# A change to a kernel

A Trainium2 kernel in raw Bass. Each change is traced through the code before it is run; then its result is given, and at the end why.

## The inputs

From the reference program:

~~~python
D_MODEL = 1024
BATCH = 1
SEQ = 256
DEPTH = 2
CTX_LEN = 256
GRID_W = 64
N_EVEN = (DEPTH + 1) // 2
N_ODD = DEPTH // 2
N_MOD = 9
D_FF = 2816
EPS = 1e-6
DA_HEADS = 4
DA_HD = 64
DA_VD = 2 * DA_HD
ML_HEADS = 4
ML_QK = 64
ML_V = 128
ML_CONV = 3
GLA_HEADS = 4
GLA_K = 128
GLA_V = 256
GLA_RANK = 16
GLA_TAU = 16.0
CHUNK = 64
Q_BLOCK = 128
ROPE_BASE = 10000.0
ROPE_AXIS = DA_HD // 2
EVEN_SPLITS = (DA_HEADS * 2 * DA_HD, DA_HEADS * 2 * DA_HD, DA_HEADS * DA_VD,
               2 * ML_HEADS * ML_QK, ML_HEADS * ML_V, ML_HEADS * ML_V, 4 * ML_HEADS)
EVEN_IN = sum(EVEN_SPLITS)
ODD_SPLITS = (GLA_HEADS * GLA_K, GLA_HEADS * GLA_K, GLA_HEADS * GLA_V, GLA_HEADS * GLA_V, 2 * GLA_RANK)
ODD_IN = sum(ODD_SPLITS)
_first_inputs = first_inputs
_narrow_inputs = first_inputs
N_MIXERS = 3
ROPE_THETA = 10000.0
LN_EPS = 1e-5
RMS_EPS = 1e-6
D_FF_2 = 4 * D_MODEL
MLA_HEADS = 8
MLA_Q_RANK = 512
MLA_KV_RANK = 256
MLA_NOPE = 128
MLA_ROPE = 64
MLA_V = 128
NA_HEADS = 16
def setup_inputs(seed=0):
    out = dict(first_inputs(seed))
    for name, value in second_inputs(seed + 1).items():
        if name != "x":
            out[name + "_2"] = value
    return out
def setup_inputs(seed=0):
    import zlib
    import numpy as np
    out = dict(_drawn_inputs(seed))
    spreads = {}
    factors = {'mlstm_conv_b': 3.464,
     'mlstm_norm_g': 3.177,
     'mla_q_norm_2': 8.0,
     'mla_kv_norm_2': 8.0,
     'na_b_qkv_2': 8.0,
     'na_rpb_2': 8.0}
    for name, (base, spread) in spreads.items():
        noise = np.random.default_rng([zlib.crc32(name.encode()), seed]).standard_normal(out[name].shape)
        drawn = base * np.exp(spread * noise) if base else spread * noise
        out[name] = jnp.asarray(drawn.astype(out[name].dtype))
    for name, factor in factors.items():
        out[name] = (out[name] * factor).astype(out[name].dtype)
    return out
~~~

## The kernel

This version passes the check below. Parts that the changes do not touch are left out, as marked.

~~~python
import math
from contextlib import ExitStack
import numpy as np
import concourse.bass as bass
from concourse import mybir
from concourse.alu_op_type import AluOpType as ALU
F32 = mybir.dt.float32
F32R = mybir.dt.float32r
BF16 = mybir.dt.bfloat16
ACT = mybir.ActivationFunctionType
AX = mybir.AxisListType
P = 128
D = 1024
DT = D // P
NC_TOK = 256
NX_TOK = 256
T = NC_TOK + NX_TOK
# ... lines 18 to 28 left out
RMS_EPS, LN_EPS = 1e-6, 1e-5
# ... lines 30 to 32 left out
CTX, LAT = slice(0, NC_TOK), slice(NC_TOK, T)
# ... lines 34 to 36 left out
    parts, at, n = [], {}, 0
# ... lines 38 to 42 left out
        at[name] = (n, n + a.shape[1])
# ... lines 44 to 76 left out
    at, n = {}, 0
    for name, w in SMALL:
        at[name] = (n, n + w)
# ... lines 80 to 110 left out
    n_up, out, at, done = len(up) // len(down), [], 0, 0
# ... lines 112 to 188 left out
CTX_PART, LAT_PART, BOTH = 0, 1, 2
COLS = (CTX, LAT, slice(0, T))
STREAMS_OF = ((0,), (1,), (0, 1))
# ... lines 192 to 200 left out
NORMS = {
# ... lines 202 to 209 left out
PLAIN = {
    "p00": ("final", (0, 1), 144, 0, 1),
    "p01": ("ln00", (0, 1), 144, 3, 4),
# ... lines 213 to 218 stand in the diff
GATES = {
    "ffn00": (0, 2, 0.5), "even_out": (0, 5, 1.0), "ffn01": (0, 8, 0.5),
# ... lines 221 to 224 left out
EVEN_Q, EVEN_K, EVEN_GATES, EVEN_MQK, EVEN_OP, EVEN_V, EVEN_WT = 0, 4, 8, 9, 13, 17, (25, 29)
EVEN_ML_Y = (33, 34, EVEN_MQK, EVEN_MQK + 2)
# ... lines 227 to 316 left out
class Ring:
    def __init__(self, first, n):
        self.first, self.n, self.i = first, n, -1
    def next(self):
        self.i = (self.i + 1) % self.n
        return self.first + self.i
def part_done(p, *slabs):
    return [("done", s) for s in slabs if p != CTX_PART]
def up_pieces(f, h, p, ring):
    if FFN[f][0] == "swiglu":
        a, b = ring.next(), ring.next()
        s = up_slab(f, h, 0)
        yield [("up", f, h, 0, p, a), ("silu", f, h, p, a), *part_done(p, s)]
        yield [("up", f, h, 1, p, b), ("mult", f, h, p, b), ("hidden", f, h, p), ("hidden_low", f, h, p), *part_done(p, s + 1)]
# ... lines 331 to 343 stand in the diff
    body = []
    for c, n in enumerate(sizes):
        for h in range(ups_at(f, c), ups_at(f, c + 1)):
            if h >= head // per:
                body += up_pieces(f, h, p, ring)
        last = c == len(sizes) - 1
# ... lines 350 to 357 stand in the diff
    over, at = len(body) - 6 - len(lead), 0
    for i, piece in enumerate(body):
# ... lines 360 to 372 left out
def out_piece(name, k, half, p, ring):
    bank = ring.next()
    halves = OUT_HALVES.get(name)
# ... lines 376 to 382 stand in the diff
    return body, [[out_piece(name, k, 0, part, ring) for k in range(DT - tail, DT)] for part in (0, 1)]
# ... lines 384 to 388 left out
    bank = ring.next()
    return [("fm", name, j, p, bank), ("fm_copy", name, j, p, bank), *part_done(p, fm_slab(name, j))]
def fm_pieces(name, ring, head=0):
# ... lines 392 to 394 left out
def tm_pieces(name, ring, only=None):
# ... lines 396 to 409 left out
        bank = ring.next()
        banks = (None, bank) if t else (bank, None)
        for at in range(0, k_slabs, n):
            yield [(kind, name, g, half, i, first + i, banks) for kind in ("tm", "tm_copy") for i in range(at, at + n)] + [
                ("done", first + i) for i in range(at, at + n) if tt == TT - 1]
def in_groups(steps, sizes):
    steps, out = list(steps), []
    for n in sizes:
        out.append(steps[:n])
        steps = steps[n:]
    return out + [steps]
def ada_norm_groups(tag, p):
    tiles = [(name, tag, k, p) for name, k in skewed(DT, ("scaled", None, "put_low"))]
    first, *rest = in_groups(tiles, (4, 5))
    return [[("sum", tag, p), ("mean", tag, p)], [("rstd_spread", tag, p)] * by_token(tag) + first, *rest]
# ... lines 425 to 432 stand in the diff
def beside(units, pieces):
# ... lines 434 to 446 left out
    ring = Ring(0, 6)
# ... lines 448 to 450 left out
    ring = Ring(4, 2)
# ... lines 452 to 461 left out
    for j, at in enumerate((12, 13, 17)):
# ... lines 463 to 474 left out
    for i, steps in enumerate(turns(4, (("spread", "ml"), ("even_norm", "ml")))):
# ... lines 476 to 495 left out
def odd_steps():
    ring = Ring(0, 6)
# ... lines 498 to 501 left out
    ring = Ring(4, 2)
# ... lines 503 to 505 left out
    steps = [step for hd in range(4) for step in gla_steps(hd)]
# ... lines 507 to 519 left out
        bank = ring.next()
# ... lines 521 to 523 left out
        bank = ring.next()
# ... lines 525 to 535 left out
def both(*pieces):
    return [step for piece in pieces for step in piece]
def mla_steps(down, ring):
    square, add = (lambda tag, k: ("small_square", tag, k)), (lambda tag, k: ("small_sum", tag, k))
# ... lines 540 to 559 left out
    ring = Ring(4, 2)
# ... lines 561 to 567 left out
    ring = Ring(4, 2)
# ... lines 569 to 577 left out
def order():
    ring = Ring(0, 6)
    head, body, (tail_c, tail_l) = ffn_pieces("ffn00", ring, 4, 6)
# ... lines 581 to 601 left out
    yield from weave([[("split", s)] for s in range(1, SLOTS - LAG)], tiles)
# ... lines 603 to 616 left out
    ring = Ring(0, 6)
# ... lines 618 to 622 left out
    head, body, (tail_c, tail_l) = ffn_pieces("ffn01", ring, 4, 6)
# ... lines 624 to 631 left out
    head, body, (tail_c, tail_l) = ffn_pieces("ffn10", ring, 4, 6)
# ... lines 633 to 649 left out
    ring = Ring(0, 6)
# ... lines 651 to 653 left out
    _, body, _ = ffn_pieces("ffn11", ring, 0, 0)
    yield from flat(body[:6])
    yield "scales", "p00"
    yield from weave(body[6:], in_groups(plain_tiles("p00", 0), [1] * 15))
    head, body = fm_pieces("mla_down", ring, 5)
    yield from weave(head[0][:1], [[("sum", "final", 1), ("mean", "final", 1)], [("rstd_spread", "final", 1), ("final_norm",)], plain_tiles("p00", 1)])
    yield from flat(head[0][1:])
# ... lines 661 to 667 stand in the diff
    yield from flat(tail_c)
    yield from weave(tail_l, layer_and_plain_groups("ln00", "p01", 0))
    head, body, (tail_c, tail_l) = ffn_pieces("mlp0", ring, 5, 6)
# ... lines 671 to 678 left out
    head, body = fm_pieces("na_k", ring, 5)
# ... lines 680 to 683 left out
    yield from flat(head[1])
    yield from flat(body)
# ... lines 686 to 692 stand in the diff
    yield "gates", "mlp1"
    _, body, _ = ffn_pieces("mlp1", ring, 0, 0)
    yield from flat(body)
# ... lines 696 to 711 left out
        self.sem, self.value, self.at = sem, 0, {}
SIGNALS = (
    "inputs", *(f"raw{i}" for i in range(SLOTS)), "cond", "cond_col", *(f"{n}{i}" for n in ("ada", "ada_first") for i in range(ADA_SLOTS)), "ml_masks",
    "gla_gate", "ctx2", "na_bv", "rpb0", "rpb1", "stored",
    "gemm", "summed", "swapped", "gates_turned", "scored", "turned", "weighed", "squares_added", "g_spread",
# ... lines 717 to 723 stand in the diff
    "even_scaled", "even_normed", "swish", "decay_act", "decay_dve", "decay_pool", "factor_act", "factor_dve",
    "factor_pool", "keys_copy", "inner_masked", "state_dve", "gla_copy", "gla_scaled", "gla_normed", "mla_scaled",
# ... lines 726 to 734 left out
        self.m, self.do, self.passed = m, engine, {}
    def wait_ge(self, name, key):
        if self.m.counting:
            return
        signal = self.m.signals[name]
        value = signal.at[key]
        if self.passed.get(name, 0) < value:
            self.passed[name] = value
            self.do.wait_ge(signal.sem, value)
    def mark(self, name, *keys, step=1):
        signal = self.m.signals[name]
        signal.value += step
        if self.m.counting:
            for key in keys:
                signal.at[key] = signal.value
        return signal.sem, step
class Model:
    def __init__(self, nc, stack, w, out):
# ... lines 753 to 756 left out
        sb = self.sb
# ... lines 758 to 760 left out
        self.hh = sb("h_high", (P, DT, T), F32R)
        self.hl = sb("h_low", (P, DT, T), F32R)
        self.mods = sb("mods", (P, 240, 2))
# ... lines 764 to 770 stand in the diff
        self.cols = [sb(f"cols{i}", (P, 8)) for i in range(6)]
        with ExitStack() as own:
            self.low = [sb(f"split_low{i}", (P, SLAB), F32R, own=own) for i in range(SLOTS)]
# ... lines 774 to 776 left out
        self.acc = self.temp[5]
        self.squares = [sb(f"square{i}", (P, T)) for i in range(2)]
        self.ada_col = sb("ada_col", (P, 12, 2))
        self.cond_col = sb("cond_col", (P, 2 * DT))
        self.bank = [stack.enter_context(nc.psum_tensor(f"bank{i}", [P, 512], F32)) for i in range(8)]
        self.ada, self.cond, self.hidden, self.hidden_low, self.big = {}, {}, {}, {}, {}
# ... lines 783 to 809 left out
    def sb(self, name, shape, dtype=F32, own=None):
        return (own or self.stack).enter_context(self.nc.sbuf_tensor(f"sb_{name}", list(shape), dtype))
    def C(self, name, rows=P):
        a, b = self.c_at[name]
        return self.const[0:rows, a:b]
    def S(self, name, j=0, n=None):
# ... lines 816 to 837 left out
def wait_for_x(lane, src, k, p):
    if src == "inputs":
        lane.wait_ge("inputs", "all")
    elif src == "final" and p == LAT_PART:
        lane.wait_ge("x_final", k)
    elif src == "final":
        lane.wait_ge("ctx2", "all")
    elif src in LAYER_NORMS:
        lane.wait_ge("ln_out", (src, k, p))
    else:
        lane.wait_ge("x_new", (src, k, p))
def wait_for_h_free(lane, tag, p, k):
    n, last = H_LAST_FIRST.get(tag, (0, None))
# ... lines 851 to 853 left out
    for part in STREAMS_OF[p]:
        if tag in H_LAST:
            lane.wait_ge("gemm", H_LAST[tag][part])
def sync_program(m, sp):
    do, w = sp.do, m.w
# ... lines 859 to 870 left out
    def cond_col():
        do.dma_start(m.cond_col[:, :], w["cond_col"]).then_inc(*sp.mark("cond_col", "all", step=16))
    def ada(n):
# ... lines 874 to 905 left out
    work = {"inputs": inputs, "fetch": fetch, "cond": cond, "cond_col": cond_col, "ada": ada, "ada_block": ada, "ml_masks": ml_masks, "gla_gate": gla_gate,
# ... lines 907 to 914 left out
def load_ada(m, lane, n):
    f, i = ada_stage(n), ada_slot(n)
    at = ADA_FIRST.index(n) if n in ADA_FIRST else n
    if at >= ADA_SLOTS:
        before = (ADA_FIRST[at - ADA_SLOTS] if at - ADA_SLOTS < len(ADA_FIRST) else at - ADA_SLOTS)
        lane.wait_ge("ada_block" if before < BLOCKS else "ada_dot", before)
    if f in REGION:
        lane.wait_ge(*REGION[f])
    lane.do.dma_start(m.ada[f][i][:, :], m.w["ada"][n, :, :]).then_inc(*lane.mark(ada_signal(n), n, step=16))
def pool_program(m, pool):
    do = pool.do
    def ada(n):
        if n % 2 == 0 and n >= 24:
            load_ada(m, pool, n)
    def add_up(kind, tag, k, p, new, other):
        acc = m.acc[:, COLS[p]]
        if k == 0:
            return
        if k > 1:
            pool.wait_ge("added", (kind, tag, k - 1, p))
# ... lines 935 to 947 stand in the diff
        do.tensor_tensor(x, x, m.C("cos"), ALU.mult).then_inc(*pool.mark("rope_cos", (which, j)))
        pool.wait_ge("rope_sin", (which, j))
        pool.wait_ge("rope_cos", (which, j))
        do.tensor_tensor(x, x, tmp, ALU.add).then_inc(*pool.mark("roped", (which, j)))
# ... lines 952 to 968 left out
    def gla_decay3(hd):
        la, cum, incl, excl = gla_tiles(m, 1)
        pool.wait_ge("decay_dve", ("rest", hd, 1))
        do.tensor_tensor(excl, excl, la, ALU.add).then_inc(*pool.mark("decay_pool", hd))
    def gla_factors(hd):
        for d in range(2):
            for p in range(2):
                kd = gla_kd(m, hd, d, p)
                pool.wait_ge("factor_act", ("kd", hd, d, p))
                do.tensor_tensor(kd, kd, m.big["odd"][:, ODD_K + hd, COLS[p]], ALU.mult).then_inc(*pool.mark("factor_pool", (hd, d)))
    def plain(tag, k, p):
        if p not in PLAIN[tag][1]:
# ... lines 981 to 987 stand in the diff
        if name in work:
            work[name](*args)
def rope_temp(m, which, j):
    if which == "even":
        return m.squares[j % 2][:, COLS[j // 2 % 2]]
    return m.temp[j + 1 if which == "mla_q" else 0][:, 0:NX_TOK]
def stat_of(m, tag, p):
    if by_token(tag):
        return m.stat[:, 2 * p:2 * p + 2]
    return m.rstd[:, :] if tag == "n00" else m.rstd[:, COLS[p]]
def by_token(tag):
    return tag in NORMS and tag != "n00" or tag in LAYER_NORMS
def wait_for_fm(lane, name):
    lane.wait_ge("fm_act", name)
    if len(FM[name][0]) > 1:
        lane.wait_ge("fm_dve", name)
# ... lines 1004 to 1012 left out
def scalar_program(m, act):
    do, identity = act.do, ACT.Identity
    squares_busy = [None, None]
    def split(s):
        act.wait_ge(f"raw{s % SLOTS}", s)
        do.activation(m.high[s % SLOTS][:, :], m.raw[s % SLOTS][:, :], identity).then_inc(*act.mark("split_high", s))
    def cond_silu(f):
        act.wait_ge("cond", f)
        do.activation(m.cond[f][:, :, :], m.cond[f][:, :, :], ACT.Silu).then_inc(*act.mark("cond_silu", f))
    def cond_col():
        act.wait_ge("cond_col", "all")
        do.activation(m.cond_col[:, :], m.cond_col[:, :], ACT.Silu).then_inc(*act.mark("cond_silu", "columns"))
    def squared(tag, k, p):
        if k >= 2:
            act.wait_ge("added", ("square", tag, max(k - 2, 1), p))
        do.activation(m.squares[k % 2][:, COLS[p]], m.x[:, k, COLS[p]], ACT.Square).then_inc(*act.mark("squared", (tag, k, p)))
    def first_square(tag, k):
        wait_for_x(act, NORMS[tag][0], k, 1)
        if k >= 2:
            act.wait_ge("summed", ("first", k - 2))
        do.activation(m.squares[k % 2][:, :], m.x[:, k, :], ACT.Square).then_inc(*act.mark("squared", (tag, k, BOTH)))
# ... lines 1034 to 1043 stand in the diff
        do.activation(m.squares[i][:, 0:n], src, ACT.Square).then_inc(*act.mark("squared", key))
        squares_busy[i] = busy
    def small_square(tag, k):
        src = sums_tile(m, tag, k)
        wait_for_tile(act, "mla_down", k + (3 if tag == "mla_q" else 1))
        square_of(k % 2, src, src.shape[-1], (tag, k), ("summed", (tag, k)))
    def mean(tag, p):
        rstd = stat_of(m, tag, p)
        act.wait_ge("mean", (tag, p))
        do.activation(rstd, rstd, ACT.Sqrt).then_inc(*act.mark("root", (tag, p)))
# ... lines 1054 to 1059 left out
    def plain(tag, k, p):
        src, _, first, shift, scale = PLAIN[tag]
        wait_for_x(act, src, k, p)
# ... lines 1063 to 1065 left out
        do.activation(m.temp[k % 5][:, COLS[p]], m.x[:, k, COLS[p]], identity, scale=m.scales[:, k, p:p + 1],
                      bias=m.mods[:, first + shift * DT + k, p:p + 1]).then_inc(*act.mark("plain", (tag, k, p)))
# ... lines 1068 to 1070 left out
    def plain_put(tag, k, p):
        act.wait_ge("plain", (tag, k, p))
        put_high(tag, k, p, m.temp[k % 5][:, COLS[p]])
    def layer_norm(tag, p):
# ... lines 1075 to 1080 left out
    def first_of(f, h, p, bank, func, name):
        src = m.bank[bank][:, :] if p == BOTH else m.bank[bank][:, 0:NC_TOK]
# ... lines 1083 to 1088 left out
    def relu(f, h, p, bank):
        first_of(f, h, p, bank, ACT.Relu, "relu")
    def hidden(f, h, p):
        i, before = h % n_hidden(f), h - n_hidden(f)
# ... lines 1093 to 1097 left out
    def fm(name, j, p, bank):
        if fm_signal(name, j) == "fm_dve":
            return
        stage = stage_of(name)
# ... lines 1102 to 1104 left out
        src = m.bank[bank][:, :] if p == BOTH else m.bank[bank][:, 0:NC_TOK]
# ... lines 1106 to 1109 left out
        stage, (first, _, k_slabs, _) = stage_of(name), TM[name]
# ... lines 1111 to 1139 left out
        do.activation(y, x, identity, scale=m.S("conv_w", 4 + j, 1), bias=m.S("conv_b", j, 1)).then_inc(*act.mark("conv_act", j))
# ... lines 1141 to 1167 left out
        at = EVEN_WT[hd % 2]
# ... lines 1169 to 1172 left out
    def weigh(kind, hd):
# ... lines 1174 to 1180 left out
        stage, tile, bank = {"da": ("even", EVEN_Q + hd, 6), "ml": ("even", EVEN_ML_Y[hd % 4], 6),
# ... lines 1182 to 1273 left out
        first, at = (MLA_QC, 0) if tag == "mla_q" else (MLA_KC, 4)
# ... lines 1275 to 1300 left out
    def mla_turn(u):
# ... lines 1302 to 1304 left out
            act.wait_ge("h_low", ("mla_c", 5))
# ... lines 1306 to 1312 stand in the diff
            "da_turn": lambda u: even_turn("da", u), "ml_turn": lambda u: even_turn("ml", u), "weigh": weigh,
# ... lines 1314 to 1342 left out
def vector_program(m, dve):
    do = dve.do
    last_low = [None]
    def split(s):
# ... lines 1347 to 1350 left out
    def ada(n):
# ... lines 1352 to 1364 left out
    def mods(first, n):
        dve.wait_ge("inputs", "all")
        b = m.S("ada_b", first, n).rearrange("p (t o) -> p t o", o=1).broadcast_to([P, n, 2])
        if first == 0:
            dve.wait_ge("ada_block", n - 1)
            src = m.bank[5][:, 0:2 * n].rearrange("p (t o) -> p t o", o=2)
        else:
            dve.wait_ge("ada_dot", first + n - 1)
            src = m.ada_col[:, 0:n, :]
        do.tensor_tensor(m.mods[:, first:first + n, :], src, b, ALU.add).then_inc(*dve.mark("mods", first))
    def scales(tag):
        if tag in NORMS:
            first, shift, scale, gain = NORMS[tag][2:]
        else:
            first, shift, scale = PLAIN[tag][2:]
        sc = m.mods[:, first + scale * DT:first + (scale + 1) * DT, :]
        dve.wait_ge("mods", mods_key(first + scale * DT, DT))
        if tag in BEFORE_SCALES:
            dve.wait_ge("plain", (BEFORE_SCALES[tag], DT - 1, LAT_PART))
        if tag in PLAIN:
            do.tensor_scalar(m.scales[:, :, :], sc, 1.0, None, ALU.add).then_inc(*dve.mark("scales", tag))
        else:
            gb = m.S("norm_g", gain, DT).rearrange("p (t o) -> p t o", o=1).broadcast_to([P, DT, 2])
            do.scalar_tensor_tensor(m.scales[:, :, :], sc, 1.0, gb, ALU.add, ALU.mult).then_inc(*dve.mark("scales", tag))
    def gates(f):
        first, gate, factor = GATES[f]
        src = m.mods[:, first + gate * DT:first + (gate + 1) * DT, :]
# ... lines 1392 to 1398 stand in the diff
        if by_token(tag) or tag == "n00":
            src = m.bank[6 + p][:, NC_TOK:NC_TOK + 2] if by_token(tag) else m.bank[6][:, :]
            dve.wait_ge("summed", (tag, p))
        else:
            src = m.bank[sums_bank(tag)][:, 0:T if p == BOTH else NX_TOK]
            dve.wait_ge("summed", (tag, tiles - 1))
        do.tensor_scalar(rstd, src, 1.0 / dim, eps, ALU.mult, ALU.add).then_inc(*dve.mark("mean", (tag, p)))
        if tag != "n00":
            reciprocal(tag, p)
    def reciprocal(tag, p):
        rstd = stat_of(m, tag, p)
        dve.wait_ge("root", (tag, p))
        do.reciprocal(rstd, rstd).then_inc(*dve.mark("rstd", (tag, p)))
    def scaled(tag, k, p):
        if by_token(tag):
            dve.wait_ge("rstd_spread", (tag, p))
        else:
            dve.wait_ge("rstd", (tag, BOTH))
# ... lines 1417 to 1422 left out
    def put_low(tag, k, p):
        first, shift = NORMS[tag][2:4]
        dve.wait_ge("h_high", (tag, k, p))
        do.scalar_tensor_tensor(m.hl[:, k, COLS[p]], m.temp[k % 5][:, COLS[p]], m.mods[:, first + shift * DT + k, p:p + 1],
                                m.hh[:, k, COLS[p]].bitcast(F32), ALU.add, ALU.subtract).then_inc(
            *dve.mark("h_low", (tag, k, p), (tag, k)))
        last_low[0] = tag, k, p
    def low_of(tag, k, p, src):
        dve.wait_ge("h_high", (tag, k, p))
        do.tensor_tensor(m.hl[:, k, COLS[p]], src, m.hh[:, k, COLS[p]].bitcast(F32), ALU.subtract).then_inc(
            *dve.mark("h_low", (tag, k, p), (tag, k)))
# ... lines 1434 to 1450 stand in the diff
        temp = m.temp[h % 2][:, COLS[p]]
        src = m.bank[bank][:, :] if p == BOTH else m.bank[bank][:, 0:NC_TOK]
        dve.wait_ge("silu", (f, h, p))
        dve.wait_ge("gemm", ("up", f, h, 1, p))
        do.tensor_tensor(temp, temp, src, ALU.mult).then_inc(*dve.mark("hidden_raw", (f, h, p)))
    def relu(f, h, p, bank):
        temp = m.temp[h % 2][:, COLS[p]]
        src = m.bank[bank][:, :] if p == BOTH else m.bank[bank][:, 0:NC_TOK]
        dve.wait_ge("relu", (f, h, p))
        do.tensor_tensor(temp, temp, src, ALU.mult).then_inc(*dve.mark("relu_squared", (f, h, p)))
    def hidden_low(f, h, p):
        i, cols = h % n_hidden(f), m.hidden_cols(f, p)
        dve.wait_ge("hidden_high", (f, h, p))
        do.tensor_tensor(m.hidden_low[f][i][:, cols], m.temp[h % 2][:, COLS[p]], m.hidden[f][i][:, cols].bitcast(F32),
                         ALU.subtract).then_inc(*dve.mark("hidden_low", (f, h, p), (f, h)))
    def add(stage, piece, k, p, bank):
        dve.wait_ge("gemm", ("x", *piece, p))
        dve.wait_ge("gates", stage)
        for s in STREAMS_OF[p]:
            x = m.x[:, k, COLS[s]]
            if stage in X_SCALED:
                dve.wait_ge("x_scaled", (X_SCALED[stage], k, s))
            do.scalar_tensor_tensor(x, m.bank[bank][:, bank_cols(p, s)], m.gates[:, k, s:s + 1], x, ALU.mult, ALU.add).then_inc(
                *dve.mark("x_new", ("x", *piece, p), (stage, k, s), (stage, k)))
    def fm(name, j, p, bank):
        if fm_signal(name, j) == "fm_act":
            return
        stage, src = stage_of(name), m.bank[bank][:, :] if p == BOTH else m.bank[bank][:, 0:NC_TOK]
# ... lines 1479 to 1486 left out
            do.tensor_scalar(dst, src, HD ** -0.5, None, ALU.mult).then_inc(*dve.mark("fm_dve", (name, j, p), (name, j), name))
        else:
            do.tensor_copy(dst, src).then_inc(*dve.mark("fm_dve", (name, j, p), (name, j), name))
    def tm(name, g, half, i, s, banks):
        stage, (first, _, k_slabs, _) = stage_of(name), TM[name]
# ... lines 1492 to 1502 left out
                do.tensor_tensor(dst, bank[:, :], m.bv[:, cols], ALU.add).then_inc(*dve.mark("tm_dve", (name, g, tt)))
            elif t == 0:
                dve.wait_ge("gemm", ("tm", name, g, tt))
                do.tensor_copy(dst, bank[:, :]).then_inc(*dve.mark("tm_dve", (name, g, tt)))
# ... lines 1507 to 1637 left out
        gain, bank = (m.neg_lam[:, 1:2], j % 3) if kind == "da" else (m.S("ml_norm_g", j, 1), 6)
# ... lines 1639 to 1708 left out
        first, at, gain = (MLA_QC, 0, "q_norm") if tag == "mla_q" else (MLA_KC, 4, "kv_norm")
# ... lines 1710 to 1734 left out
        at = (2 - 2 * (u % 2)) * GRID_W
# ... lines 1736 to 1742 left out
    def pair_normalise(kind, u, n):
        col = m.cols[u % 6]
        dve.wait_ge("exped", (kind, u, 1))
        do.reciprocal(col[:, 4:6], col[:, 2:4]).then_inc(*dve.mark("recip", (kind, u)))
# ... lines 1747 to 1761 left out
    def final_norm():
        dve.wait_ge("rstd_spread", ("final", LAT_PART))
        for k in range(DT):
            x = m.x[:, k, LAT]
# ... lines 1766 to 1772 stand in the diff
            "even_norm": even_norm, "gla_decay1": gla_decay1, "gla_decay2": gla_decay2, "gla_decay3": gla_decay3,
            "gla_factors": gla_factors, "gla_scores": gla_scores, "gla_state": gla_state, "gla_chunk": gla_chunk,
# ... lines 1775 to 1785 left out
def tensor_program(m, pe):
    do = pe.do
    read = {}
    def free(bank):
        if bank in read:
            pe.wait_ge(*read[bank])
    def products(out, terms, start=True, stop=True):
        for j, (wait, ah, al, bh, bl) in enumerate(terms):
# ... lines 1794 to 1802 left out
    def h_product(bank, tag, s, p):
        free(bank)
        pe.wait_ge("split_low", s)
        return products(m.bank[bank][:, 0:T if p == BOTH else NC_TOK], [
            (("h_low", (tag, k, p) if p in H_PARTS.get(tag, (0, 1)) else (tag, k)), *columns_of(s % SLOTS, k), *m.h_term(k, p)) for k in range(DT)])
    def rstd_spread(tag, p):
        pe.wait_ge("rstd", (tag, p))
        for j in range(NC_TOK // P):
            last = do.matmul(m.bank[6 + p][:, j * P:(j + 1) * P], m.stat[:, 2 * p + j:2 * p + j + 1].broadcast_to([P, P]), m.C("ident"),
                             start=True, stop=True)
        last.then_inc(*pe.mark("rstd_spread", (tag, p)))
        read[6 + p] = ("x_final", DT - 1) if tag == "final" else ("scaled" if tag in NORMS else "ln_scaled", (tag, DT - 1, p))
    def ada_block(n):
        tile = m.ada["ffn00"][ada_slot(n)]
        pe.wait_ge(ada_signal(n), n)
        pe.wait_ge("cond_silu", "columns")
# ... lines 1819 to 1821 left out
        last.then_inc(*pe.mark("ada_block", n))
        read[5] = "mods", 0
    def first_square(tag, k):
        pe.wait_ge("inputs", "all")
        pe.wait_ge("squared", (tag, k, BOTH))
        do.matmul(m.bank[6][:, :], m.C("ones"), m.squares[k % 2][:, :], start=k == 0, stop=k == DT - 1).then_inc(
            *pe.mark("summed", ("first", k), (tag, BOTH)))
        read[6] = "mean", (tag, BOTH)
    def sum_of_squares(tag, p):
        pe.wait_ge("added", ("square", tag, DT - 1, p))
        free(6 + p)
        for j in range(NC_TOK // P):
            last = do.matmul(m.bank[6 + p][:, NC_TOK + j:NC_TOK + j + 1], m.acc[:, COLS[p]][:, j * P:(j + 1) * P], m.C("ones")[:, 0:1],
# ... lines 1835 to 1846 stand in the diff
        if k == 0:
            free(bank)
        pe.wait_ge("squared", (tag, k))
        do.matmul(m.bank[bank][:, 0:n], m.C("ones"), m.squares[k % 2][:, 0:n], start=k == 0, stop=k == tiles - 1).then_inc(
            *pe.mark("summed", (tag, k)))
        read[bank] = "mean", (tag, p)
    def up(f, h, ab, p, bank):
        s = up_slab(f, h, ab)
        h_product(bank, H_OF[f], s, p).then_inc(*pe.mark("gemm", ("up", f, h, ab, p), s))
        read[bank] = ("relu_squared" if n_up(f) == 1 else "hidden_raw" if ab else "silu"), (f, h, p)
    def down(f, c, k, p, bank):
# ... lines 1858 to 1873 left out
        read[bank] = "x_new", ("x", f, c, k, p)
    def fm(name, j, p, bank):
        s = fm_slab(name, j)
        h_product(bank, H_OF[name], s, p).then_inc(*pe.mark("gemm", ("fm", name, j, p), s))
        read[bank] = fm_signal(name, j), (name, j, p)
# ... lines 1879 to 1893 left out
        read[bank] = "x_new", ("x", name, k, half, p)
    def tm(name, g, half, i, s, banks):
        stage, (_, first, k_slabs, _) = stage_of(name), TM[name]
# ... lines 1897 to 1929 left out
        read[7] = "fcol", "copy"
# ... lines 1931 to 1940 left out
        read[bank] = "rope_sin", (which, j)
# ... lines 1942 to 1956 left out
        read[bank] = "turn_copy", (kind, u)
# ... lines 1958 to 1988 left out
        read[6] = "weigh_copy", ("na", 2 * pair + 1)
    def weigh(kind, hd):
# ... lines 1991 to 1996 left out
        stage, first, col, wt, bank = {
# ... lines 1998 to 2000 left out
        vals, at = m.vals(stage, first), wt[hd % 2]
# ... lines 2002 to 2006 left out
        read[bank] = "weigh_copy", (kind, hd)
# ... lines 2008 to 2013 left out
        read[7] = "even_mean", kind
# ... lines 2015 to 2030 left out
        read[2] = "ml_weighted", u
    def spread(kind, j):
        bank = j % 3 if kind == "da" else 6
# ... lines 2034 to 2037 left out
        read[bank] = "even_scaled", (kind, j)
# ... lines 2039 to 2077 left out
        return do.matmul(out, a, b, start=start, stop=True, skip_group_check=True)
# ... lines 2079 to 2090 left out
        at = [n, N_CHUNKS - 1 - n]
# ... lines 2092 to 2117 left out
        read[bank] = "uq_out", 2 * i + t
# ... lines 2119 to 2124 left out
        read[bank] = "uk_out", 4 * i + t
# ... lines 2126 to 2141 left out
    def na_scores(u):
# ... lines 2143 to 2145 left out
        for c in range(2):
            free((2 * u + c) % 3)
        for c in range(2):
            bank, rows = (2 * u + c) % 3, slice(HD * c, HD * c + HD)
# ... lines 2150 to 2156 stand in the diff
            "gla_scores": gla_scores, "gla_state": gla_state, "gla_inner": gla_inner, "gla_sum": gla_sum, "gla_chunk": gla_chunk,
            "uq": uq, "uk": uk, "mla_scores": mla_scores, "na_scores": na_scores}
# ... lines 2159 to 2187 left out
~~~

## The check

Each version is built for the chip and then run in the instruction-level simulator with its race detector on. The run must end, and the outputs must be finite and agree with the reference within bounds. A version can fail by a data race, a semaphore race, a deadlock, NaN or inf, wrong values, a read of memory that it has not written, or a refusal by the build. The simulator fills memory that was never written with NaN and refuses most reads of bytes that still belong to an earlier tile.

## Change 1, to the kernel above

~~~diff
--- before.py
+++ after.py
@@ -213,6 +213,7 @@
     "p10": ("ln01", (1,), 192, 0, 1),
     "p11": ("ln10", (1,), 192, 3, 4),
 }
+NEAR, LESS_BANK = 4, 5
 LAYER_NORMS = {"ln00": ("mla_out", 0, 0), "ln01": ("mlp0", 0, 1), "ln10": ("na_out", 1, 0), "ln11": ("mlp1", 1, 1)}
 NORM_AFTER = {"ffn00": "n01", "even_out": "n02", "ffn01": "n10", "ffn10": "n11", "odd_out": "n12", "ffn11": "final",
               "mla_out": "ln00", "mlp0": "ln01", "na_out": "ln10", "mlp1": "ln11"}
@@ -331,13 +332,20 @@
     else:
         a = ring.next()
         yield [("up", f, h, 0, p, a), ("relu", f, h, p, a), ("hidden", f, h, p), ("hidden_low", f, h, p), *part_done(p, up_slab(f, h, 0))]
-def down_piece(f, c, k, p, ring, square):
+def down_piece(f, c, k, p, ring, final):
     bank, n = ring.next(), SIZES[f][c]
     done = [down_slab(f, c, b) for b in range(k * n, k * n + n) if b % 8 == 7]
     steps = [("down", f, c, k, p, bank), ("add", f, (f, c, k), k, p, bank), *part_done(p, *done)]
-    return steps + [(square, NORM_AFTER[f], k, s) for s in STREAMS_OF[p]] if square else steps
-def square_step(stage):
-    return "add_mean" if NORM_AFTER[stage] in LAYER_NORMS else "square"
+    return steps + norm_steps(f, k, p) if final else steps
+def norm_steps(stage, k, p):
+    tag = NORM_AFTER[stage]
+    if tag not in LAYER_NORMS:
+        return [("square", tag, k, s) for s in STREAMS_OF[p]]
+    if k < NEAR:
+        return [("add_near", tag, k, s) for s in STREAMS_OF[p]]
+    steps = [("near_sum", tag, s) for s in STREAMS_OF[p]] if k == NEAR else []
+    tiles = range(NEAR + 1) if k == NEAR else (k,)
+    return steps + [("centre", tag, i, s) for s in STREAMS_OF[p] for i in tiles]
 def ffn_pieces(f, ring, head, tail):
     p, sizes, per = FFN[f][3], SIZES[f], n_up(f)
     first = [[piece for h in range(head // per) for piece in up_pieces(f, h, part, ring)] for part in (0, 1)]
@@ -350,8 +358,8 @@
         for k in range(DT - tail if last else DT):
             if tail and last and k == DT - tail - 1:
                 body.append([("ready", down_slab(f, c, 8 * n - 1))])
-            body.append(down_piece(f, c, k, p, ring, square_step(f) if last else None))
-    end = [[down_piece(f, len(sizes) - 1, k, part, ring, square_step(f)) for k in range(DT - tail, DT)] for part in (0, 1)]
+            body.append(down_piece(f, c, k, p, ring, last))
+    end = [[down_piece(f, len(sizes) - 1, k, part, ring, True) for k in range(DT - tail, DT)] for part in (0, 1)]
     return first, body, end
 def with_ada(f, body, lead=()):
     _, first, n, _ = FFN[f]
@@ -376,7 +384,7 @@
     slab = SLAB0[name] + (4 * half + k // 2 if halves else k)
     done = part_done(p, slab) if not halves or k % 2 else []
     final = half == 1 or not halves
-    squares = [(square_step(name), NORM_AFTER[name], k, s) for s in STREAMS_OF[p]] if final else []
+    squares = norm_steps(name, k, p) if final else []
     return [("out", name, k, half, p, bank), ("add", name, (name, k, half), k, p, bank), *done, *squares]
 def out_pieces(name, ring, tail):
     body = [out_piece(name, k, 0, OUTS[name], ring) for k in range(DT - tail)]
@@ -425,8 +433,7 @@
 def plain_tiles(tag, p):
     return [(name, tag, k, p) for name, k in skewed(DT, ("plain", None, "plain_put"))]
 def layer_norm_groups(tag, p):
-    return [[("mean_sum", tag, p), ("centre", tag, p)], [], [("sum", tag, p), ("mean", tag, p)],
-            [("rstd_spread", tag, p), ("layer_norm", tag, p)]]
+    return [[("ln_sums", tag, p), ("ln_mean", tag, p)], [("rstd_spread", tag, p), ("layer_norm", tag, p)]]
 def layer_and_plain_groups(tag, plain, p):
     return layer_norm_groups(tag, p) + in_groups(plain_tiles(plain, p), (6,))
 PRODUCTS = ("fm", "tm", "out", "uq", "uk")
@@ -661,7 +668,7 @@
     yield "gates", "mla_out"
     yield from flat(head[1])
     yield from mla_steps(body, ring)
-    ring = Ring(0, 6)
+    ring = Ring(0, LESS_BANK)
     tail_c, tail_l = [[out_piece("mla_out", k, 1, part, ring) for k in range(DT)] for part in (0, 1)]
     yield "cond", "mlp0", 1
     yield "scales", "p01"
@@ -686,7 +693,7 @@
     yield "na_bias", 0
     yield from flat(fm_pieces("na_q", ring)[1][:5])
     yield from na_steps(ring)
-    ring = Ring(0, 6)
+    ring = Ring(0, LESS_BANK)
     yield "scales", "p11"
     yield from flat([out_piece("na_out", k, 1, LAT_PART, ring) for k in range(DT)])
     yield from flat(layer_and_plain_groups("ln10", "p11", 1))
@@ -717,7 +724,7 @@
     "spread", "decay_in", "keys_turned", "inner_scored", "state_in", "inner_out", "chunk_in", "chunk_out",
     "split_high", "split_low", "cond_silu", "ada_dot", "ada_block", "mods", "scales", "gates", "squared", "added", "mean", "root", "rstd", "rstd_spread",
     "scaled", "h_high", "h_low", "silu", "relu", "relu_squared", "hidden_raw", "hidden_high", "hidden_low", "x_new",
-    "x_final", "x_scaled", "plain", "centred", "ln_scaled", "ln_out", "fm_act", "fm_dve", "tm_act", "tm_dve",
+    "x_final", "x_scaled", "plain", "centred", "less_added", "less_sum", "ln_scaled", "ln_out", "fm_act", "fm_dve", "tm_act", "tm_dve",
     "gate_act", "gate_dve", "fcol", "floor_act", "lambda_dve", "lambda_act", "rope_sin", "rope_cos", "roped",
     "conv_act", "conv_dve", "conv_out", "out_gate", "maxed", "exped", "turn_copy", "recip", "first_scaled", "combined",
     "weigh_copy", "ml_masked", "ml_weighted", "ml_den", "even_mean", "even_root", "even_rstd",
@@ -764,7 +771,7 @@
         self.scales = sb("scales", (P, DT, 2))
         self.gates = sb("gates", (P, DT, 2))
         self.rstd = sb("rstd", (P, T))
-        self.stat = sb("stat", (P, 4))
+        self.stat = sb("stat", (P, 12))
         self.fcol = sb("fcol", (P, 2 * TT * 8))
         self.floor = sb("floor", (P, TT * 8))
         self.neg_lam = sb("neg_lam", (P, 4))
@@ -935,13 +942,23 @@
         do.tensor_tensor(acc, other if k == 1 else acc, new, ALU.add).then_inc(*pool.mark("added", (kind, tag, k, p)))
     def square(tag, k, p):
         pool.wait_ge("squared", (tag, k, p))
+        if k == 1 and tag in LAYER_NORMS:
+            pool.wait_ge("summed", ("near", tag, p))
         add_up("square", tag, k, p, m.squares[k % 2][:, COLS[p]], m.squares[0][:, COLS[p]])
-    def add_mean(tag, k, p):
+    def add_near(tag, k, p):
         wait_for_x(pool, LAYER_NORMS[tag][0], k, p)
         add_up("x", tag, k, p, m.x[:, k, COLS[p]], m.x[:, 0, COLS[p]])
-    def centre(tag, p):
-        for k in range(DT):
-            square(tag, k, p)
+    def centre(tag, k, p):
+        if k == DT - 1:
+            return
+        square(tag, k, p)
+        if k > NEAR:
+            less = m.rstd[:, COLS[p]]
+            pool.wait_ge("centred", (tag, k, p))
+            if k > NEAR + 1:
+                pool.wait_ge("less_added", (tag, k - 1, p))
+            do.tensor_tensor(less, m.x[:, NEAR, COLS[p]] if k == NEAR + 1 else less, m.x[:, k, COLS[p]], ALU.add).then_inc(
+                *pool.mark("less_added", (tag, k, p)))
     def rope(which, j, bank):
         x, tmp = rope_tile(m, which, j), rope_temp(m, which, j)
         pool.wait_ge("swapped", (which, j))
@@ -981,7 +998,7 @@
             return
         pool.wait_ge("plain", (tag, k, p))
         do.tensor_scalar(m.x[:, k, COLS[p]], m.x[:, k, COLS[p]], ALPHA, None, ALU.mult).then_inc(*pool.mark("x_scaled", (tag, k, p)))
-    work = {"ada": ada, "square": square, "add_mean": add_mean, "centre": centre,
+    work = {"ada": ada, "square": square, "add_near": add_near, "centre": centre,
             "rope": rope, "da_normalise": da_normalise, "ml_normalise": ml_normalise, "even_norm": even_norm,
             "gla_decay3": gla_decay3, "gla_factors": gla_factors, "plain": plain}
     for name, *args in schedule():
@@ -1034,10 +1051,9 @@
     def square(tag, k, p):
         wait_for_x(act, NORMS[tag][0], k, p)
         squared(tag, k, p)
-    def centre(tag, p):
-        for k in range(DT):
-            act.wait_ge("centred", (tag, k, p))
-            squared(tag, k, p)
+    def centre(tag, k, p):
+        act.wait_ge("centred", (tag, k, p))
+        squared(tag, k, p)
     def square_of(i, src, n, key, busy):
         if squares_busy[i]:
             act.wait_ge(*squares_busy[i])
@@ -1306,7 +1322,7 @@
         pair_turn("mla", u, pair, qt, n_keys(qt) // P, MLA_WT)
     def na_turn(u):
         pair_turn("na", u, u // 2, 2 + u % 2, TT, NA_WT)
-    work = {"split": split, "cond_silu": cond_silu, "cond_col": cond_col, "square": square, "first_square": first_square, "centre": centre, "small_square": small_square, "mean": mean,
+    work = {"split": split, "cond_silu": cond_silu, "cond_col": cond_col, "square": square, "first_square": first_square, "centre": centre, "ln_mean": mean, "small_square": small_square, "mean": mean,
             "scaled": scaled, "plain": plain, "plain_put": plain_put, "layer_norm": layer_norm, "silu": silu, "relu": relu,
             "hidden": hidden, "fm_copy": fm, "tm_copy": tm,
             "forget": forget, "lambda": lam, "conv": conv, "out_gate": out_gate, "da_scores": da_scores,
@@ -1392,7 +1408,9 @@
         dve.wait_ge("mods", mods_key(first + gate * DT, DT))
         do.tensor_scalar(m.gates[:, :, :], src, factor, None, ALU.mult).then_inc(*dve.mark("gates", f))
     def spread(tag, p):
-        return m.bank[6 + p][:, 0:NC_TOK] if by_token(tag) else m.rstd[:, COLS[p]]
+        if by_token(tag):
+            return m.bank[6 + p][:, 0:NC_TOK]
+        return m.rstd[:, COLS[p]]
     def mean(tag, p):
         tiles, dim, eps = SUMS[tag]
         rstd = stat_of(m, tag, p)
@@ -1434,17 +1452,48 @@
     def plain_put(tag, k, p):
         low_of(tag, k, p, m.temp[k % 5][:, COLS[p]])
         last_low[0] = tag, k, p
-    def centre(tag, p):
-        dve.wait_ge("summed", ("mean", tag, p))
-        for k in range(DT):
-            x = m.x[:, k, COLS[p]]
-            do.scalar_tensor_tensor(x, m.bank[6 + p][:, 0:NC_TOK], -1.0 / D, x, ALU.mult, ALU.add).then_inc(
-                *dve.mark("centred", (tag, k, p)))
+    def centre(tag, k, p):
+        x = m.x[:, k, COLS[p]]
+        if k == 0:
+            dve.wait_ge("summed", ("near", tag, p))
+        if k >= NEAR:
+            wait_for_x(dve, LAYER_NORMS[tag][0], k, p)
+        do.scalar_tensor_tensor(x, m.bank[6 + p][:, 0:NC_TOK], -1.0 / (NEAR * P), x, ALU.mult, ALU.add).then_inc(
+            *dve.mark("centred", (tag, k, p)))
+        if k == DT - 1:
+            less, acc = m.rstd[:, COLS[p]], m.acc[:, COLS[p]]
+            dve.wait_ge("less_added", (tag, k - 1, p))
+            dve.wait_ge("centred", (tag, k, p))
+            do.tensor_tensor(less, less, x, ALU.add).then_inc(*dve.mark("less_sum", (tag, p)))
+            dve.wait_ge("added", ("square", tag, k - 1, p))
+            dve.wait_ge("squared", (tag, k, p))
+            do.tensor_tensor(acc, acc, m.squares[k % 2][:, COLS[p]], ALU.add).then_inc(*dve.mark("less_sum", ("squares", tag, p)))
+    def less(tag, k, p):
+        x = m.x[:, k, COLS[p]]
+        do.scalar_tensor_tensor(x, m.bank[LESS_BANK][:, 0:NC_TOK], -1.0 / D, x, ALU.mult, ALU.add).then_inc(
+            *dve.mark("centred", ("all", tag, k, p)))
+    def ln_mean(tag, p):
+        means = m.stat[:, 4 + 4 * p:8 + 4 * p]
+        dve.wait_ge("summed", (tag, p))
+        do.tensor_scalar(means, m.bank[6 + p][:, NC_TOK:NC_TOK + 4], 1.0 / D, None, ALU.mult).then_inc(*dve.mark("mean", ("both", tag, p)))
+        dve.wait_ge("mean", ("both", tag, p))
+        do.tensor_tensor(means[:, 2:4], means[:, 2:4], means[:, 2:4], ALU.mult).then_inc(*dve.mark("mean", ("less", tag, p)))
+        dve.wait_ge("mean", ("less", tag, p))
+        do.scalar_tensor_tensor(stat_of(m, tag, p), means[:, 0:2], LN_EPS, means[:, 2:4], ALU.add, ALU.subtract).then_inc(
+            *dve.mark("mean", (tag, p)))
+        dve.wait_ge("summed", ("spread", tag, p))
+        less(tag, 0, p)
+        reciprocal(tag, p)
+        for k in range(1, NEAR):
+            less(tag, k, p)
     def layer_norm(tag, p):
         _, layer, which = LAYER_NORMS[tag]
         dve.wait_ge("rstd_spread", (tag, p))
         for k in range(DT):
             x = m.x[:, k, COLS[p]]
+            if k + NEAR < DT:
+                less(tag, k + NEAR, p)
+            dve.wait_ge("centred", ("all", tag, k, p))
             do.scalar_tensor_tensor(x, x, m.S("ln", (4 * layer + 2 * which) * DT + k, 1), spread(tag, p),
                                     ALU.mult, ALU.mult).then_inc(*dve.mark("ln_scaled", (tag, k, p)))
     def mult(f, h, p, bank):
@@ -1766,7 +1815,7 @@
             do.scalar_tensor_tensor(x, x, m.S("final_g", k, 1), spread("final", LAT_PART), ALU.mult, ALU.mult).then_inc(
                 *dve.mark("x_final", k))
     work = {"split": split, "ada": ada, "mods": mods, "scales": scales, "gates": gates, "mean": mean, "rstd": reciprocal, "scaled": scaled,
-            "put_low": put_low, "plain_put": plain_put, "centre": centre, "layer_norm": layer_norm, "mult": mult, "relu": relu,
+            "put_low": put_low, "plain_put": plain_put, "centre": centre, "ln_mean": ln_mean, "layer_norm": layer_norm, "mult": mult, "relu": relu,
             "hidden_low": hidden_low, "add": add, "fm_copy": fm, "tm_copy": tm, "forget": forget, "lambda": lam,
             "rope": rope, "conv": conv, "da_scores": da_scores, "da_normalise": da_normalise, "da_combine": da_combine,
             "ml_weights": ml_weights, "ml_normalise": ml_normalise, "ml_combine": ml_combine, "even_stat": even_stat,
@@ -1835,12 +1884,27 @@
                              start=True, stop=True)
         last.then_inc(*pe.mark("summed", (tag, p)))
         read[6 + p] = "mean", (tag, p)
-    def mean_sum(tag, p):
-        pe.wait_ge("added", ("x", tag, DT - 1, p))
+    def near_sum(tag, p):
+        pe.wait_ge("added", ("x", tag, NEAR - 1, p))
         free(6 + p)
         do.matmul(m.bank[6 + p][:, 0:NC_TOK], m.C("ones"), m.acc[:, COLS[p]], start=True, stop=True).then_inc(
-            *pe.mark("summed", ("mean", tag, p)))
+            *pe.mark("summed", ("near", tag, p)))
         read[6 + p] = "centred", (tag, DT - 1, p)
+    def ln_sums(tag, p):
+        less, at = m.rstd[:, COLS[p]], NC_TOK + 2
+        pe.wait_ge("less_sum", (tag, p))
+        free(6 + p)
+        for j in range(NC_TOK // P):
+            do.matmul(m.bank[6 + p][:, at + j:at + j + 1], less[:, j * P:(j + 1) * P], m.C("ones")[:, 0:1], start=True, stop=True)
+        free(LESS_BANK)
+        do.matmul(m.bank[LESS_BANK][:, 0:NC_TOK], m.C("ones"), less, start=True, stop=True).then_inc(*pe.mark("summed", ("spread", tag, p)))
+        read[LESS_BANK] = "centred", ("all", tag, DT - 1, p)
+        pe.wait_ge("less_sum", ("squares", tag, p))
+        for j in range(NC_TOK // P):
+            last = do.matmul(m.bank[6 + p][:, NC_TOK + j:NC_TOK + j + 1], m.acc[:, COLS[p]][:, j * P:(j + 1) * P], m.C("ones")[:, 0:1],
+                             start=True, stop=True)
+        last.then_inc(*pe.mark("summed", (tag, p)))
+        read[6 + p] = "mean", (tag, p)
     def small_sum(tag, k):
         tiles, bank = SUMS[tag][0], sums_bank(tag)
         n, p = (NX_TOK, LAT_PART) if tag[0] == "gla" else (T, BOTH)
@@ -2150,7 +2214,7 @@
             do.matmul(m.bank[bank][:, :], m.na_q[rows, tile, qt * P:(qt + 1) * P], m.big["na"][rows, NA_K + tile, :],
                       start=True, stop=True).then_inc(*pe.mark("scored", ("na", u, c)))
             read[bank] = "exped", ("na", u, c)
-    work = {"sum": sum_of_squares, "rstd_spread": rstd_spread, "first_square": first_square, "ada_block": ada_block, "mean_sum": mean_sum, "small_sum": small_sum, "up": up, "down": down, "fm": fm,
+    work = {"sum": sum_of_squares, "rstd_spread": rstd_spread, "first_square": first_square, "ada_block": ada_block, "near_sum": near_sum, "ln_sums": ln_sums, "small_sum": small_sum, "up": up, "down": down, "fm": fm,
             "out": out, "tm": tm, "forget": forget, "rope": rope, "da_scores": da_scores, "da_turn": da_turn,
             "ml_turn": ml_turn, "mla_turn": mla_turn, "na_turn": na_turn, "weigh": weigh, "sum_squares": sum_squares,
             "ml_weights": ml_weights, "spread": spread, "gla_decay0": gla_decay0, "gla_keys": gla_keys,
~~~

### Trace

1. The hunks in order.
- Constants `NEAR, LESS_BANK = 4, 5`.
- `norm_steps` replaces `square_step`: `add_near` for k 0-3, `near_sum` plus centres 0-4 at k=4, one centre each at k=5,6,7.
- `down_piece` and `out_piece` call it.
- `layer_norm_groups` becomes `ln_sums`, `ln_mean`, then spread and layer_norm.
- Two rings shrink to banks 0-4.
- Signals `less_added` and `less_sum` are added; `stat` grows from 4 to 12 columns.
- Pool: acc guard, `add_near`, per-tile `centre`, partial sum in `m.rstd`.
- ACT: per-tile `centre`, and `ln_mean` mapped to `mean`.
- DVE: `spread` reworded; new `centre`, `less`, `ln_mean`, changed `layer_norm`.
- PE: `near_sum` and `ln_sums` on banks 6+p and 5. Work tables follow.

2. Arithmetic. The near mean is the ones-product of x0..x3 divided by `NEAR * P` = 512. After subtraction, y0..y3 sum to zero per token, so the total over 1024 features is the sum of y4..y7. Pool forms y4+y5 at k=5 and adds y6 at k=6; DVE adds y7. `less` subtracts that sum over D=1024. Squares: Pool adds tiles 0..6 and DVE adds tile 7. Variance is the mean square plus `LN_EPS`, minus the squared remaining mean. `means[:, 0:2]` comes from bank columns 256,257 (squares) and `means[:, 2:4]` from 258,259 (less). `at = NC_TOK + 2` agrees, so the algebra closes.

3. `acc` has two lives. Can Pool's squares overwrite it before PE has read the near sum? PE waits `added ("x", tag, 3, p)`, which Pool marks at k=3. Pool at square k=1 waits `summed ("near", tag, p)` before writing acc; at k=0 `add_up` returns without writing. DVE's final acc add waits `added (square, 6)` and `squared (7)`. PE reads acc only after `less_sum ("squares", ...)`. Closed.

4. Squares buffers. ACT at k=2 waits added 1, at k=6 added 4, at k=7 added 5, so squares[1] has been read for tile 5. Tile 7 is now read by DVE rather than Pool. The next layer norm's tile 1 is written after `centred` of that tag. That wait descends from near_sum and the gemms following the preceding norm, which followed `less_sum`. Closed for the layer norms printed.

5. `m.rstd[:, COLS[p]]` as accumulator. First write at k=5: Pool waits `centred (tag, 5, p)`, and the same counter covers tile 4, so x4 is centred as well. At k=6 it waits `less_added` 5. DVE at k=7 waits `less_added` 6 and `centred` 7, covering both its own x write and Pool's write. This wait is needed, since the Trainium skill on VectorE says its drain does not make a same-engine read-after-write safe. PE waits `less_sum (tag, p)`. `stat_of` sends every layer norm and later by-token norm to `stat`, so rstd's remaining users are n00 and the small norms, which precede the attention output. The mla scaling body is left out, but its results feed that output. The next layer norm's Pool write follows PE's previous read through ln_mean, rstd and the later gemms.

6. x hazards. DVE `centre(0)` overwrites x0 after `summed near`, and Pool's near reads precede that sum. At k>=4 DVE waits for `x_new` itself; for k<4 the near chain covers DVE's own earlier add. `less(0)` rewrites x0 after `summed (tag, p)`. That sum needs both `less_sum` marks, hence every ACT square read and Pool's x4..x6 reads. For tile 7 the `squared` wait is explicit. In `layer_norm`, trip k=0 issues less(4) then waits `("all", tag, 0, p)`; k=3 issues less(7); k=7 waits `("all", tag, 7, p)`. Tiles 0..3 got theirs in ln_mean. Each tile is lessened once and waited before it is scaled.

7. Bank 6+p. near_sum waits `free(6 + p)`, writes columns 0:256 and registers `centred (tag, 7, p)`. ln_sums frees on that, then writes 258 and 259, later 256 and 257. Could DVE still read the bank meanwhile? Its last reader before is centre(7), which the free covers; next is ln_mean, after `summed (tag, p)`. rstd_spread writes 0:256 only after `rstd`, marked by the reciprocal behind the mean reads. Every product is a single start/stop matmul, so clearing the has_written bits of the whole bank damages no open group; the PSUM page says data stays and only bits are cleared. Columns 258/259 therefore survive the later starts.

8. Bank 5. `free(LESS_BANK)` waits for the last registered reader, then the product is written and `centred ("all", tag, 7, p)` registered. In ln_mean, the wait for `summed (tag, p)` has a higher value than `("spread", ...)`, and PE matmuls complete in program order, so the second wait is already met. Could tail or mlp pieces write bank 5 while DVE reads it? The mla_out ring is 0..4 and mlp0 inherits it; na_out and mlp1 likewise. Stages that do use bank 5 go through `free` in every printed PE routine. Lines 671-678 are left out; a later ring user would meet the same registered reader. The p=1 product waits for all eight p=0 less reads.

9. Deadlock. In tail_c at k=4, PE does its product then near_sum; Pool needs x0..x3, already produced; DVE's centre waits for PE. At k=7 DVE marks centred 7 first, ACT squares, Pool has finished 6, then DVE adds. ACT's squared(6) needs added 4, which depends on nothing later. PE ln_sums(p=0) and rstd_spread(p=0) precede ln_sums(p=1), whose bank-5 free needs DVE layer_norm(p=0), which needs only rstd_spread(p=0). In ln_mean, DVE waits `root`; ACT's Sqrt waits `mean (tag, p)`, marked before that wait. No cycle appears.

10. Keys. Removed keys are `summed ("mean", ...)`, `added ("x", tag, k, p)` for k = 4 to 7 and `added ("square", tag, 7, p)` for layer norms; printed waits for them went with `mean_sum`, `add_mean`, the old `centre` and the `sum` step. mlp0's body does k=0,1 with BOTH and the tails k=2..7 per stream; STREAMS_OF gives each stream its own add_near and exactly one near_sum at k=4. Each new signal has one marking engine: `less_added` Pool, `less_sum` DVE.

11. Small tile and operands. `means` is stat 4:8 for p=0 and 8:12 for p=1, clear of the rstd columns 0:4. The multiply waits `("both")` and the subtraction waits `("less")`, so both VectorE chains are guarded. Pool touches only SBUF. Each DVE instruction has at most one PSUM input, and all operands start at partition 0. Stationary slices are 128 columns, outputs at most 256 columns. Growth is 32 bytes per partition; two more signals are a small number, though the total cannot be formed.

12. Weighing. No fault was found. The riskiest new access is DVE rewriting x and reading bank 5 across ln_mean and layer_norm while PE moves to the other stream; `read[LESS_BANK] = "centred", ("all", tag, DT - 1, p)` closes it. Second is the acc reuse, closed by `pool.wait_ge("summed", ("near", tag, p))`. The residual risk lies in unseen bank-5 or rstd users. The forecast is a pass.

Verdict before the run: it passes the check (chance of passing: 80 in 100).

### Result

The version passed the check. It also gave the right result on a Trainium2 chip.

## Why change 1 passed

A near version failed with a data race:

~~~text
PsumBankConflict: PSUM bank conflict (core 0): Activation READ(bank6) and the earlier PE WRITE(bank6) both use PSUM bank 6, partitions 0-31, and nothing orders them: the earlier instruction is PE instruction #10319 and engine Activation is only synchronized with PE instructions through #10316.
Prior Instruction I-11791 :  PE Matmult out=[dt.float32@bank6_set+257:[[512, 128], [1, 1]]] in=[dt.float32@sb_const_set+128:[[1282, 128], [1, 1]], dt.float32@sb_temp5_set+128:[[512, 128], [1, 128]]] start_tensor_calc=True stop_tensor_calc=True tile_size=(128, 128) tile_position=(0, 0)  update:S[summed]++1
[cut]
~~~

From that version to this one (the hunks that bear on the fault; 4 others are left out):

~~~diff
--- before.py
+++ after.py
@@ -214,5 +214,5 @@
     "p11": ("ln10", (1,), 192, 3, 4),
 }
-NEAR = 4
+NEAR, LESS_BANK = 4, 5
 LAYER_NORMS = {"ln00": ("mla_out", 0, 0), "ln01": ("mlp0", 0, 1), "ln10": ("na_out", 1, 0), "ln11": ("mlp1", 1, 1)}
 NORM_AFTER = {"ffn00": "n01", "even_out": "n02", "ffn01": "n10", "ffn10": "n11", "odd_out": "n12", "ffn11": "final",
@@ -669,5 +669,5 @@
     yield from flat(head[1])
     yield from mla_steps(body, ring)
-    ring = Ring(0, 6)
+    ring = Ring(0, LESS_BANK)
     tail_c, tail_l = [[out_piece("mla_out", k, 1, part, ring) for k in range(DT)] for part in (0, 1)]
     yield "cond", "mlp0", 1
@@ -694,5 +694,5 @@
     yield from flat(fm_pieces("na_q", ring)[1][:5])
     yield from na_steps(ring)
-    ring = Ring(0, 6)
+    ring = Ring(0, LESS_BANK)
     yield "scales", "p11"
     yield from flat([out_piece("na_out", k, 1, LAT_PART, ring) for k in range(DT)])
@@ -1057,9 +1055,4 @@
         act.wait_ge("centred", (tag, k, p))
         squared(tag, k, p)
-    def ln_mean(tag, p):
-        act.wait_ge("summed", ("less", tag, p))
-        do.activation(m.stat[:, 4 + 2 * p:6 + 2 * p], m.bank[6 + p][:, NC_TOK + 2:NC_TOK + 4], ACT.Square, scale=1.0 / D).then_inc(
-            *act.mark("less_squared", (tag, p)))
-        mean(tag, p)
     def square_of(i, src, n, key, busy):
         if squares_busy[i]:
@@ -1330,5 +1323,5 @@
     def na_turn(u):
         pair_turn("na", u, u // 2, 2 + u % 2, TT, NA_WT)
-    work = {"split": split, "cond_silu": cond_silu, "cond_col": cond_col, "square": square, "first_square": first_square, "centre": centre, "ln_mean": ln_mean, "small_square": small_square, "mean": mean,
+    work = {"split": split, "cond_silu": cond_silu, "cond_col": cond_col, "square": square, "first_square": first_square, "centre": centre, "ln_mean": mean, "small_square": small_square, "mean": mean,
             "scaled": scaled, "plain": plain, "plain_put": plain_put, "layer_norm": layer_norm, "silu": silu, "relu": relu,
             "hidden": hidden, "fm_copy": fm, "tm_copy": tm,
@@ -1478,13 +1471,15 @@
     def less(tag, k, p):
         x = m.x[:, k, COLS[p]]
-        do.scalar_tensor_tensor(x, m.bank[6 + p][:, 0:NC_TOK], -1.0 / D, x, ALU.mult, ALU.add).then_inc(
+        do.scalar_tensor_tensor(x, m.bank[LESS_BANK][:, 0:NC_TOK], -1.0 / D, x, ALU.mult, ALU.add).then_inc(
             *dve.mark("centred", ("all", tag, k, p)))
     def ln_mean(tag, p):
-        stat, src = stat_of(m, tag, p), m.bank[6 + p]
+        means = m.stat[:, 4 + 4 * p:8 + 4 * p]
         dve.wait_ge("summed", (tag, p))
-        do.tensor_scalar(stat, src[:, NC_TOK:NC_TOK + 2], 1.0 / D, LN_EPS, ALU.mult, ALU.add).then_inc(*dve.mark("mean", ("square", tag, p)))
-        dve.wait_ge("less_squared", (tag, p))
-        dve.wait_ge("mean", ("square", tag, p))
-        do.tensor_tensor(stat, stat, m.stat[:, 4 + 2 * p:6 + 2 * p], ALU.subtract).then_inc(*dve.mark("mean", (tag, p)))
+        do.tensor_scalar(means, m.bank[6 + p][:, NC_TOK:NC_TOK + 4], 1.0 / D, None, ALU.mult).then_inc(*dve.mark("mean", ("both", tag, p)))
+        dve.wait_ge("mean", ("both", tag, p))
+        do.tensor_tensor(means[:, 2:4], means[:, 2:4], means[:, 2:4], ALU.mult).then_inc(*dve.mark("mean", ("less", tag, p)))
+        dve.wait_ge("mean", ("less", tag, p))
+        do.scalar_tensor_tensor(stat_of(m, tag, p), means[:, 0:2], LN_EPS, means[:, 2:4], ALU.add, ALU.subtract).then_inc(
+            *dve.mark("mean", (tag, p)))
         dve.wait_ge("summed", ("spread", tag, p))
         less(tag, 0, p)
@@ -1863,6 +1858,5 @@
         pe.wait_ge("rstd", (tag, p))
         for j in range(NC_TOK // P):
-            at = spread_at(tag) + j * P
-            last = do.matmul(m.bank[6 + p][:, at:at + P], m.stat[:, 2 * p + j:2 * p + j + 1].broadcast_to([P, P]), m.C("ident"),
+            last = do.matmul(m.bank[6 + p][:, j * P:(j + 1) * P], m.stat[:, 2 * p + j:2 * p + j + 1].broadcast_to([P, P]), m.C("ident"),
                              start=True, stop=True)
         last.then_inc(*pe.mark("rstd_spread", (tag, p)))
@@ -1902,7 +1896,8 @@
         free(6 + p)
         for j in range(NC_TOK // P):
-            last = do.matmul(m.bank[6 + p][:, at + j:at + j + 1], less[:, j * P:(j + 1) * P], m.C("ones")[:, 0:1], start=True, stop=True)
-        last.then_inc(*pe.mark("summed", ("less", tag, p)))
-        do.matmul(m.bank[6 + p][:, 0:NC_TOK], m.C("ones"), less, start=True, stop=True).then_inc(*pe.mark("summed", ("spread", tag, p)))
+            do.matmul(m.bank[6 + p][:, at + j:at + j + 1], less[:, j * P:(j + 1) * P], m.C("ones")[:, 0:1], start=True, stop=True)
+        free(LESS_BANK)
+        do.matmul(m.bank[LESS_BANK][:, 0:NC_TOK], m.C("ones"), less, start=True, stop=True).then_inc(*pe.mark("summed", ("spread", tag, p)))
+        read[LESS_BANK] = "centred", ("all", tag, DT - 1, p)
         pe.wait_ge("less_sum", ("squares", tag, p))
         for j in range(NC_TOK // P):
~~~

The easiest place to break is the pair of PSUM banks in `ln_sums`. PE issues three groups there: the less columns 258 and 259, the full-width spread, and the square columns 256 and 257.

In the near version all three went into bank 6+p, and ACT waited only for `summed ("less", tag, p)` before reading columns 258:260. The message shows this. ACT is synchronized through PE #10316, and the conflicting write is #10319 at `bank6_set+257`. The three matmuls after the less mark are the spread, column 256 and column 257, so the count fits. The columns differ but the bank is the same. The PSUM page states the rule: engines must be kept apart by bank × quadrant, not by address.

Here ACT's `ln_mean` is plain `mean`, which works on `stat` in SBUF. DVE reads columns 256:260 once, after `dve.wait_ge("summed", (tag, p))`, which the last PE write of the group marks.

The spread goes to `m.bank[LESS_BANK]`, so the `less` reads stay off bank 6+p while `rstd_spread` writes it. In the near version, `less` for tiles 1 to 3 followed the reciprocal that frees `rstd_spread`, in the same bank; that pair is likely a second conflict, not run. `Ring(0, LESS_BANK)` keeps the neighbouring products off bank 5, and `read[LESS_BANK]` holds back its next user.

The trace in hindsight. The forecast was right. Step 7 decided it: bank 6+p is next read by ln_mean "after `summed (tag, p)`", behind every PE write of the group. Steps 8 and 12 add bank 5.

Step 8 overstates one thing: bank 5 users "go through `free` in every printed PE routine". The printed lines of `ada_block`, which ends with `read[5] = "mods", 0`, show no `free`; part of its body is left out.

Step 10's split of mlp0 into BOTH and per-stream tails needs the `FFN` table, and step 9's order of the two streams needs the ln00 latent call; both are left out. The simulator pass settles the trace's open doubts about unseen users of bank 5 and `rstd` for that check. The chip run gave the right result.

To carry over. When a change lets one engine read part of a PSUM bank early, check every later matmul into that bank and not only those on the same columns. The reader must wait for the last of them, or PE must wait for the read before the later product, as `free(6 + p)` does in `ln_sums`, or the later product needs its own bank or quadrant.
